# A change to a kernel

A Trainium2 kernel in raw Bass for eight cores. Each change is traced through the code before it is run; then its result is given, and at the end why.

## The reference

~~~python
import math
import jax, jax.numpy as jnp
from jax import lax
import numpy as np
D_MODEL = 1024
BATCH = 4
SEQ = 8192
DEPTH = 1
HEAD_DIM = 64
ATTN_HEADS = 8
KV_HEADS = 2
Q_PER_KV = ATTN_HEADS // KV_HEADS
WINDOW = 128
BLOCK = 128
ATTN_WIDTH = ATTN_HEADS * HEAD_DIM
KV_WIDTH = KV_HEADS * HEAD_DIM
POOL_WINDOWS = (2, 4, 8, 16)
POOL_GROUPS = len(POOL_WINDOWS)
POOL_WIDTH = D_MODEL - ATTN_WIDTH
POOL_GROUP_DIM = POOL_WIDTH // POOL_GROUPS
MIX_WIDTH = ATTN_WIDTH + POOL_WIDTH
IN_WIDTH = ATTN_WIDTH + 2 * KV_WIDTH + POOL_WIDTH
D_FF = ((8 * D_MODEL // 3 + 127) // 128) * 128
N_MOD = 9
ALPHA = (2.0 * DEPTH) ** 0.25
BETA = (8.0 * DEPTH) ** -0.25
LN_EPS = 1e-5
NEG_INF = -1e30
kernel_name = "hybrid_swa_sink_pool_macaron_deepnorm_adaln"
def _ln_stats(x):
    xf = x.astype(jnp.float32)
    mu = jnp.mean(xf, axis=-1, keepdims=True)
    var = jnp.mean(jnp.square(xf - mu), axis=-1, keepdims=True)
    return (xf - mu) * lax.rsqrt(var + LN_EPS)
def layer_norm(x, g, b):
    y = _ln_stats(x) * g.astype(jnp.float32) + b.astype(jnp.float32)
    return y.astype(x.dtype)
def modulate(x, shift, scale):
    y = _ln_stats(x) * (1.0 + scale[:, None, :].astype(jnp.float32)) + shift[:, None, :].astype(jnp.float32)
    return y.astype(x.dtype)
def swiglu(h, w_gate, w_up, w_down):
    return (jax.nn.silu(h @ w_gate) * (h @ w_up)) @ w_down
def sliding_window_sink_attention(q, k, v, sinks):
    b, s = q.shape[0], q.shape[1]
    nb = s // BLOCK
    qb = q.reshape(b, nb, BLOCK, KV_HEADS, Q_PER_KV, HEAD_DIM)
    kb = k.reshape(b, nb, BLOCK, KV_HEADS, HEAD_DIM)
    vb = v.reshape(b, nb, BLOCK, KV_HEADS, HEAD_DIM)
    pad = ((0, 0), (1, 0), (0, 0), (0, 0), (0, 0))
    kcat = jnp.concatenate([jnp.pad(kb, pad)[:, :-1], kb], axis=2)
    vcat = jnp.concatenate([jnp.pad(vb, pad)[:, :-1], vb], axis=2)
    scores = jnp.einsum('bnqkgd,bnjkd->bnkgqj', qb, kcat).astype(jnp.float32) * (HEAD_DIM ** -0.5)
    qpos = jnp.arange(BLOCK)[:, None] + BLOCK
    kpos = jnp.arange(2 * BLOCK)[None, :]
    rel = qpos - kpos
    band = (rel >= 0) & (rel < WINDOW)
    blk = jnp.arange(nb)[:, None, None]
    valid = band[None] & ((blk > 0) | (kpos >= BLOCK)[None])
    scores = jnp.where(valid[None, :, None, None], scores, NEG_INF)
    sink = sinks.astype(jnp.float32).reshape(1, 1, KV_HEADS, Q_PER_KV, 1, 1)
    m = jnp.maximum(jnp.max(scores, axis=-1, keepdims=True), sink)
    p = jnp.exp(scores - m)
    probs = p / (jnp.sum(p, axis=-1, keepdims=True) + jnp.exp(sink - m))
    out = jnp.einsum('bnkgqj,bnjkd->bnqkgd', probs.astype(v.dtype), vcat)
    return out.reshape(b, s, ATTN_WIDTH)
def multiscale_pool(p, w_mix, ch_scale):
    b, s, _ = p.shape
    pf = p.astype(jnp.float32)
    cs = jnp.pad(jnp.cumsum(pf, axis=1), ((0, 0), (1, 0), (0, 0)))
    t = jnp.arange(s)
    pooled = []
    for g, w in enumerate(POOL_WINDOWS):
        sl = slice(g * POOL_GROUP_DIM, (g + 1) * POOL_GROUP_DIM)
        csg = cs[:, :, sl]
        lo = jnp.take(csg, jnp.maximum(t + 1 - w, 0), axis=1)
        cnt = jnp.minimum(t + 1, w).astype(jnp.float32)[None, :, None]
        pooled.append((csg[:, 1:] - lo) / cnt - pf[:, :, sl])
    pooled = jnp.stack(pooled, axis=2).astype(p.dtype)
    mixed = jnp.einsum('bsgc,gcd->bsgd', pooled, w_mix)
    return mixed.reshape(b, s, POOL_WIDTH) * ch_scale
def token_mix(h, w_in, sinks, pool_w_mix, pool_scale, w_out):
    b, s, _ = h.shape
    proj = h @ w_in
    q = proj[..., :ATTN_WIDTH].reshape(b, s, ATTN_HEADS, HEAD_DIM)
    k = proj[..., ATTN_WIDTH:ATTN_WIDTH + KV_WIDTH].reshape(b, s, KV_HEADS, HEAD_DIM)
    v = proj[..., ATTN_WIDTH + KV_WIDTH:ATTN_WIDTH + 2 * KV_WIDTH].reshape(b, s, KV_HEADS, HEAD_DIM)
    pin = proj[..., ATTN_WIDTH + 2 * KV_WIDTH:]
    a = sliding_window_sink_attention(q, k, v, sinks)
    m = multiscale_pool(pin, pool_w_mix, pool_scale)
    return jnp.concatenate([a, m], axis=-1) @ w_out
def setup_inputs(seed: int = 0) -> dict:
    key = jax.random.key(seed)
    ks = jax.random.split(key, 24)
    L, D, F = DEPTH, D_MODEL, D_FF
    nrm = lambda k, shape, s: jax.random.normal(k, shape, jnp.float32) * s
    col_scale = jnp.concatenate([
        jnp.ones((ATTN_WIDTH + KV_WIDTH,), jnp.float32),
        jnp.full((KV_WIDTH + POOL_WIDTH,), BETA, jnp.float32)])
    return {
        "x": nrm(ks[0], (BATCH, SEQ, D), 1.0),
        "c": nrm(ks[1], (BATCH, D), 1.0),
        "w_ada": nrm(ks[2], (L, D, N_MOD * D), 0.5 * D ** -0.5),
        "b_ada": nrm(ks[3], (L, N_MOD * D), 0.02),
        "ffn1_w_gate": nrm(ks[4], (L, D, F), D ** -0.5),
        "ffn1_w_up": nrm(ks[5], (L, D, F), BETA * D ** -0.5),
        "ffn1_w_down": nrm(ks[6], (L, F, D), BETA * F ** -0.5),
        "ln1_g": 1.0 + nrm(ks[7], (L, D), 0.02),
        "ln1_b": nrm(ks[8], (L, D), 0.02),
        "w_in": nrm(ks[9], (L, D, IN_WIDTH), D ** -0.5) * col_scale,
        "attn_sinks": nrm(ks[10], (L, ATTN_HEADS), 0.5),
        "pool_w_mix": nrm(ks[11], (L, POOL_GROUPS, POOL_GROUP_DIM, POOL_GROUP_DIM), POOL_GROUP_DIM ** -0.5),
        "pool_scale": 1.0 + nrm(ks[12], (L, POOL_WIDTH), 0.1),
        "w_out": nrm(ks[13], (L, MIX_WIDTH, D), BETA * MIX_WIDTH ** -0.5),
        "ln2_g": 1.0 + nrm(ks[14], (L, D), 0.02),
        "ln2_b": nrm(ks[15], (L, D), 0.02),
        "ffn2_w_gate": nrm(ks[16], (L, D, F), D ** -0.5),
        "ffn2_w_up": nrm(ks[17], (L, D, F), BETA * D ** -0.5),
        "ffn2_w_down": nrm(ks[18], (L, F, D), BETA * F ** -0.5),
        "ln3_g": 1.0 + nrm(ks[19], (L, D), 0.02),
        "ln3_b": nrm(ks[20], (L, D), 0.02),
    }
def reference(x, c, w_ada, b_ada, ffn1_w_gate, ffn1_w_up, ffn1_w_down, ln1_g, ln1_b,
              w_in, attn_sinks, pool_w_mix, pool_scale, w_out, ln2_g, ln2_b,
              ffn2_w_gate, ffn2_w_up, ffn2_w_down, ln3_g, ln3_b):
    b = x.shape[0]
    for l in range(DEPTH):
        mod = (jax.nn.silu(c) @ w_ada[l] + b_ada[l]).reshape(b, N_MOD, D_MODEL)
        sh1, sc1, g1 = mod[:, 0], mod[:, 1], mod[:, 2]
        sh2, sc2, g2 = mod[:, 3], mod[:, 4], mod[:, 5]
        sh3, sc3, g3 = mod[:, 6], mod[:, 7], mod[:, 8]
        h = modulate(x, sh1, sc1)
        y = swiglu(h, ffn1_w_gate[l], ffn1_w_up[l], ffn1_w_down[l])
        x = layer_norm(ALPHA * x + 0.5 * g1[:, None, :] * y, ln1_g[l], ln1_b[l])
        h = modulate(x, sh2, sc2)
        y = token_mix(h, w_in[l], attn_sinks[l], pool_w_mix[l], pool_scale[l], w_out[l])
        x = layer_norm(ALPHA * x + g2[:, None, :] * y, ln2_g[l], ln2_b[l])
        h = modulate(x, sh3, sc3)
        y = swiglu(h, ffn2_w_gate[l], ffn2_w_up[l], ffn2_w_down[l])
        x = layer_norm(ALPHA * x + 0.5 * g3[:, None, :] * y, ln3_g[l], ln3_b[l])
    return x
~~~

## The kernel

This version passes the check below. Parts that the changes do not touch are left out, as marked.

~~~python
import numpy as np
import ml_dtypes
from collections import deque
from contextlib import ExitStack
import concourse.bass as bass
import concourse.mybir as mybir
from concourse.bass_utils import run_bass_kernel_spmd
F32 = mybir.dt.float32
BF16 = mybir.dt.bfloat16
ALU = mybir.AluOpType
AF = mybir.ActivationFunctionType
D = 1024
FF = 2816
NFC = 22
SEQ = 8192
NOWN = 32
NBLK = 33
TOK_OWN = 4096
ALPHA = 2.0 ** 0.25
LN_EPS = 1e-5
EPS_POST = LN_EPS / (ALPHA * ALPHA)
POOL_WINDOWS = (2, 4, 8, 16)
ENG = ("pe", "act", "dve", "pool", "sp")
PG = 2048
NPAGE = 33
GSC = (0.5 / ALPHA, 1.0 / ALPHA, 0.5 / ALPHA)
class Buf:
    def __init__(self, name):
        self.name = name
        self.last_w = None
        self.readers = {}
        self.overlaps = []
def tie(a, b):
    a.overlaps.append(b)
    b.overlaps.append(a)
class Prog:
    def __init__(self, nc, es):
        self.nc = nc
        self.es = es
        self.sems = {e: es.enter_context(nc.semaphore("s_" + e)) for e in ENG}
        self.cnt = {e: 0 for e in ENG}
        self.dcnt = {}
        self.q = {e: [] for e in ENG}
        self.waited = {e: {} for e in ENG}
    def sem(self, name):
        self.sems[name] = self.es.enter_context(self.nc.semaphore(name))
        self.dcnt[name] = 0
        return name
    def op(self, eng, fn, reads=(), writes=(), dma=None, waits=()):
        need = {}
        def add(ev):
            if ev is not None and need.get(ev[0], 0) < ev[1]:
                need[ev[0]] = ev[1]
        for b in reads:
            add(b.last_w)
        for b in writes:
            for o in [b] + b.overlaps:
                add(o.last_w)
                for ev in o.readers.items():
                    add(ev)
        for ev in waits:
            add(ev)
        wl = []
        for k, v in need.items():
            if k == eng == "pe":
                continue
            if self.waited[eng].get(k, 0) >= v:
                continue
            self.waited[eng][k] = v
            wl.append((k, v))
        if dma is not None:
            self.dcnt[dma] += 16
            ev = (dma, self.dcnt[dma])
        else:
            self.cnt[eng] += 1
            ev = (eng, self.cnt[eng])
        self.q[eng].append((wl, fn, ev))
        for b in reads:
            if b.readers.get(ev[0], 0) < ev[1]:
                b.readers[ev[0]] = ev[1]
        for b in writes:
            b.last_w = ev
            b.readers = {}
        return ev
    def flush(self, block):
        qs, sems = self.q, self.sems
        def mk(eng):
            def body(e):
                for wl, fn, ev in qs[eng]:
                    for k, v in wl:
                        e.wait_ge(sems[k], v)
                    fn(e).then_inc(sems[ev[0]], 1 if ev[0] in ENG else 16)
            return body
        block.tensor(mk("pe"))
# ... lines 95 to 99 left out
    def __init__(self, P, name, tiles):
        self.t = tiles
        self.B = [Buf(f"{name}{i}") for i in range(len(tiles))]
        self.ld = [P.sem(f"l_{name}{i}") for i in range(len(tiles))]
        self.st = [P.sem(f"t_{name}{i}") for i in range(len(tiles))]
        self.free = deque(range(len(tiles)))
class Banks:
    def __init__(self):
        self.busy = [False] * 8
        self.stamp = [0] * 8
        self.clock = 0
        self.B = [Buf(f"ps{i}") for i in range(8)]
    def get(self, n):
        best = None
        for b in range(8):
            if self.busy[b] or (n == 2 and (b % 2 or self.busy[b + 1])):
                continue
            key = max(self.stamp[b:b + n])
            if n == 1 and not self.busy[b ^ 1]:
                key += 4
            if best is None or key < best[0]:
                best = (key, b)
        b = best[1]
        for i in range(b, b + n):
            self.busy[i] = True
        return b
    def free(self, b, n):
        self.clock += 1
        for i in range(b, b + n):
            self.busy[i] = False
            self.stamp[i] = self.clock
def build_program():
    nc = bass.Bass("TRN2", target_bir_lowering=False)
    def din(name, shape, dt=F32):
        return nc.dram_tensor(name, list(shape), dt, kind="ExternalInput").ap()
    x_c = din("x_c", [NBLK, 128, D])
    c_row = din("c_row", [1, D])
    adaT = din("adaT", [72, 128, D])
    bcol_d = din("bcol", [128, 72])
# ... lines 139 to 145 left out
    small_d = din("small", [128, 9])
    ident_d = din("ident", [128, 128], BF16)
    masks_d = din("masks", [128, 3 * 128], BF16)
    amat_d = din("amat", [128, 12 * 128], BF16)
    out_c = nc.dram_tensor("out_c", [NOWN, 128, D], F32, kind="ExternalOutput").ap()
    scr_x1 = nc.dram_tensor("scr_x1", [NBLK, 128, D], F32).ap()
    scr_x2 = nc.dram_tensor("scr_x2", [NOWN, 128, D], F32).ap()
    scr_n = [nc.dram_tensor(f"scr_n{i}", [NBLK, 128, D], BF16).ap() for i in range(3)]
    scr_g = [nc.dram_tensor(f"scr_g{i}", [1, D], F32).ap() for i in range(3)]
    with ExitStack() as es:
        P = Prog(nc, es)
        def sb(name, shape, dt=F32):
            return es.enter_context(nc.sbuf_tensor("t_" + name, list(shape), dt))
        W = sb("W", [128, NPAGE * PG], BF16)
        aTt = sb("aT", [128, NFC * 512], BF16)
        hT = sb("hT", [128, 8, 512], BF16)
# ... lines 162 to 167 left out
        crow = sb("crow", [128, D])
        ident = sb("ident", [128, 128], BF16)
        ones = sb("ones", [128, 64], BF16)
        msc = sb("msc", [128, 9, 8])
        bcol = sb("bcol", [128, 9, 8])
        small = sb("small", [128, 9])
# ... lines 174 to 181 left out
        ps = es.enter_context(nc.psum_tensor("ps", [128, 8, 512], F32))
        aT = aTt[:].rearrange("p (f n) -> p f n", n=512)
        n_t = [nn[:, i * D:(i + 1) * D] for i in range(3)]
        B_page = [Buf(f"pg{i}") for i in range(NPAGE)]
# ... lines 186 to 195 left out
        B_crow, s_crow = Buf("crow"), P.sem("d_crow")
        B_const, s_const = Buf("const"), P.sem("d_const")
        B_msc = [Buf(f"msc{r}") for r in range(9)]
# ... lines 199 to 204 left out
        bk = Banks()
        def bp(b, n=1):
            return bk.B[b:b + n]
        def pair(b):
            return ps[:, b:b + 2, :].rearrange("p a n -> p (a n)")
# ... lines 210 to 213 left out
        LNP = [(lng0, B_lng, s_lng, lnb0, B_lnb, s_lnb), (crow, B_crow, s_crow, gate, B_gate, s_gate),
               (lng0, B_lng, s_lng, lnb0, B_lnb, s_lnb)]
        AO = 5120
# ... lines 217 to 228 left out
        def region(name, lo, hi):
            b = Buf(name)
            for f in range(NFC):
                if f * 512 < hi and lo < (f + 1) * 512:
                    tie(b, B_aT[f])
            return b
        def inpage(name, *pages):
            b = Buf(name)
            for p in pages:
                tie(b, B_page[p])
            return b
# ... lines 240 to 261 left out
        H = [hT[:], aTt[:, 0:4096].rearrange("p (k n) -> p k n", n=512), n_t[2].rearrange("p (k n) -> p k n", n=128)]
        B_H = [[Buf(f"hT{i}") for i in range(8)], [region(f"hB{i}", i * 512, (i + 1) * 512) for i in range(8)], [nr.B[2]] * 8]
        s_H = [[P.sem(f"d_h{i}{q}") for q in range(2)] for i in range(3)]
        lanes = {"post": deque(), "pre": deque(), "w": deque()}
        def tick(n=1):
            for _ in range(n):
                for q in lanes.values():
                    while q:
                        try:
                            next(q[0])
                            break
                        except StopIteration:
                            q.popleft()
        def finish_lane(*names):
            while any(lanes[k] for k in names):
                tick()
        def take(ring):
            while not ring.free:
                tick()
            return ring.free.popleft()
        def gtake(ring):
            while not ring.free:
                yield
            return ring.free.popleft()
        ctr = {"sg": 0, "pre": 0, "post": 0}
        def nxt(k, n):
            v = ctr[k] % n
            ctr[k] += 1
            return v
        def stat_slot(lane):
            return nxt(lane, 4) + (4 if lane == "pre" else 0)
        def load(dst, src, buf, sem, eng="sp", reads=(), waits=()):
            return P.op(eng, lambda e: e.dma_start(out=dst, in_=src), reads=reads, writes=[buf], dma=sem, waits=waits)
        def load_ln(i, both=(0, 1)):
            g, Bg, sg_, b, Bb, sb_ = LNP[i]
            if 0 in both:
                load(g[:], lng_d[i].partition_broadcast(128), Bg, sg_)
            if 1 in both:
                load(b[:], lnb_d[i].partition_broadcast(128), Bb, sb_)
        def gu_page(f, fc):
            return fc if f == 0 else (11 + fc if fc < 8 else 14 + fc if fc < 19 else fc)
        def dn_page(f, fc):
            return 22 + fc // 2 if f == 0 else fc // 2
        def dn_off(f, fc):
            return (22 * PG if f == 0 else 0) + fc * D
        def cast_gu(f, fc, waits=()):
            p = gu_page(f, fc)
            P.op("pool", lambda e: e.dma_start(out=W[:, p * PG:(p + 1) * PG], in_=wgu_d[f][fc]), writes=[B_page[p]],
                 dma=s_page[p], waits=waits)
        def cast_dn(f, i):
            p = dn_page(f, 2 * i)
            P.op("pool", lambda e: e.dma_start(out=W[:, p * PG:(p + 1) * PG].rearrange("p (c n) -> p c n", n=D),
                                               in_=wdn_d[f][2 * i:2 * i + 2].rearrange("c p n -> p c n")),
                 writes=[B_page[p]], dma=s_page[p])
        def xs_load(src, B_src, waits=()):
            k = yield from gtake(xs)
            load(xs_t[k][:], src, xs.B[k], xs.ld[k], reads=[B_src], waits=waits)
            return k
        def dot(v, Bs, j):
            r, kk = divmod(j, 8)
            P.op("dve", lambda e: e.scalar_tensor_tensor(out=v, in0=v, scalar=1.0, in1=crow[:], op0=ALU.mult,
                                                         op1=ALU.mult, accum_out=msc[:, r, kk:kk + 1]),
                 reads=Bs + [B_crow], writes=Bs + [B_msc[r]])
            if kk == 7:
                mod_bias(r)
        def gate_out(i):
            r = 3 * i + 2
            P.op("dve", lambda e: e.tensor_scalar_mul(out=gsq[:, 0:8], in0=msc[:, r, :], scalar1=GSC[i]),
                 reads=[B_msc[r]], writes=[B_gsq])
            P.op("dve", lambda e: e.transpose(out=gsT[:], in_=gsq[:]), reads=[B_gsq], writes=[B_gsT])
            to = scr_g[i].rearrange("o (k q j) -> (o k) q j", q=4, j=32)
            for q in range(4):
                ev = P.op("sp", lambda e, q=q: e.dma_start(out=to[:, q, :], in_=gsT[32 * q:32 * q + 8, :]), reads=[B_gsT], dma=s_scg)
            B_scg[i].last_w = ev
        def mod_bias(r):
            if r % 3 == 2:
                P.op("dve", lambda e: e.tensor_tensor(out=msc[:, r, :], in0=msc[:, r, :], in1=bcol[:, r, :], op=ALU.add),
                     reads=[B_const, B_msc[r]], writes=[B_msc[r]])
                gate_out(r // 3)
            else:
                P.op("dve", lambda e: e.scalar_tensor_tensor(out=msc[:, r, :], in0=msc[:, r, :], scalar=float(r % 3),
                                                             in1=bcol[:, r, :], op0=ALU.add, op1=ALU.add),
                     reads=[B_const, B_msc[r]], writes=[B_msc[r]])
        def staged(items, use, ahead=2, rest=0, waits=()):
            pend = deque()
            for i, (src, B_src) in enumerate(items):
                k = yield from xs_load(src, B_src, waits if i == 0 else ())
                pend.append((k, i))
                yield
# ... lines 351 to 360 left out
        def mods(lo, hi, ahead, rest=0):
            def use(k, i):
                dot(xs_t[k][:], [xs.B[k]], lo + i)
                xs.free.append(k)
            yield from staged([(adaT[j], B_none) for j in range(lo, hi)], use, ahead, rest)
        def load_gate(i, dst, buf, sem):
            load(dst, scr_g[i].partition_broadcast(128), buf, sem, reads=[B_scg[i]])
        def fold_out():
# ... lines 369 to 379 left out
            def use(k, c):
# ... lines 381 to 383 left out
                else:
                    b = bk.get(2)
                    def mm(e):
                        for h in range(2):
                            ins = e.matmul(ps[:, b + h, :], lhsT=xs_t[kw][:, c * 128:(c + 1) * 128],
                                           rhs=xs_t[k][:, h * 512:(h + 1) * 512], start=True, stop=True)
                        return ins
# ... lines 391 to 399 left out
            yield from staged([(w_out_d[(c + 4) % 8], B_none) for c in range(8)], use, 1)
        def stats(src, B_src, s):
            for h in range(2):
                P.op("dve", lambda e, h=h: e.bn_stats(out=stt[:, s, h, :], in_=src[:, h * 512:(h + 1) * 512]), reads=[B_src], writes=[B_st[s]])
        def finish_stats(s, eps):
            P.op("dve", lambda e: e.bn_aggr(out=mv[:, s, :], in_=stt[:, s, :, :].rearrange("p a s -> p (a s)")), reads=[B_st[s]], writes=[B_st[s]])
            P.op("dve", lambda e: e.tensor_scalar_add(out=rs[:, s, 0:1], in0=mv[:, s, 1:2], scalar1=eps), reads=[B_st[s]], writes=[B_st[s]])
            P.op("pool", lambda e: e.tensor_tensor(out=rs[:, s, 1:2], in0=rs[:, s, 0:1], in1=mhalf[:], op=ALU.pow),
                 reads=[B_st[s], B_ones], writes=[B_rs[s]])
        def normalize(dst, B_dst, src, B_src, s):
            P.op("dve", lambda e: e.tensor_scalar(out=dst, in0=src, scalar1=mv[:, s, 0:1], scalar2=rs[:, s, 1:2], op0=ALU.subtract, op1=ALU.mult),
                 reads=[B_src, B_st[s], B_rs[s]], writes=[B_dst])
        def store(dst, B_dst, ring, k, eng="pool"):
            P.op(eng, lambda e: e.dma_start(out=dst, in_=ring.t[k] if ring is nr else ring.t[k][:]), reads=[ring.B[k]], writes=[B_dst],
                 dma=(ring.st if eng == "pool" else s_na)[k])
        def load_hT(a, blks, hb, rows=None):
            nb = len(blks)
            src = scr_n[a][blks[0]:blks[0] + nb].rearrange("b p d -> (b p) d")
            for q in range(2):
                P.op("sp", lambda e, q=q: e.dma_start_transpose(out=H[hb][:, 4 * q:4 * q + 4, 0:nb * 128], in_=src[:, q * 512:(q + 1) * 512]),
                     reads=[B_n[a][b] for b in blks], writes=B_H[hb][4 * q:4 * q + 4], dma=s_H[hb][q])
        def modulate(mi, hb, nb, engs):
            for kc in range(8):
                sc, sh = msc[:, 3 * mi + 1, kc:kc + 1], msc[:, 3 * mi, kc:kc + 1]
                v = H[hb][:, kc, 0:nb * 128]
                rd = [B_H[hb][kc], B_msc[3 * mi], B_msc[3 * mi + 1]]
                if engs[kc] == "d":
                    P.op("dve", lambda e, v=v, sc=sc, sh=sh: e.tensor_scalar(out=v, in0=v, scalar1=sc, scalar2=sh, op0=ALU.mult, op1=ALU.add),
                         reads=rd, writes=[B_H[hb][kc]])
                else:
                    P.op("act", lambda e, v=v, sc=sc, sh=sh: e.activation(out=v, in_=v, func=AF.Identity, scale=sc, bias=sh),
                         reads=rd, writes=[B_H[hb][kc]])
        def pre_gen(f, blks, done, waits=()):
            a = 2 * f
            pend, stq = deque(), deque()
            def use(k, i):
                s = stat_slot("pre")
                stats(xs_t[k], xs.B[k], s)
                finish_stats(s, LN_EPS)
                pend.append((k, s, blks[i]))
            def norm():
                k, s, blk = pend.popleft()
                kn = yield from gtake(nr)
                normalize(n_t[kn], nr.B[kn], xs_t[k][:], xs.B[k], s)
                xs.free.append(k)
                yield
                yield
                store(scr_n[a][blk], B_n[a][blk], nr, kn, "act")
                nr.free.append(kn)
                done.append(blk)
            src = [(x_c[b], B_none) if f == 0 else (scr_x2[b], B_x2[b]) for b in blks]
            for _ in staged(src, use, 1, waits=waits):
                yield
                if pend:
                    yield from norm()
            while pend:
                yield from norm()
        outs = []
        def post_gen(f, k, blk):
# ... lines 459 to 477 left out
            stats(r, B, s2)
            yield
            finish_stats(s2, LN_EPS)
            kn = yield from gtake(nr)
            yield
            normalize(n_t[kn], nr.B[kn], r[:], B, s2)
            store(scr_n[1][blk], B_n[1][blk], nr, kn)
            xs.free.append(k)
            nr.free.append(kn)
        def gateup(f, fc, T, split=False):
            b = bk.get(2)
            pg = gu_page(f, fc)
            def mm(e, kcs=range(8)):
                for kc in kcs:
                    for gu in range(2):
                        o = pg * PG + gu * 1024 + kc * 128
                        ins = e.matmul(ps[:, b + gu, 0:T], lhsT=W[:, o:o + 128], rhs=hT[:, kc, 0:T], start=(kc == 0), stop=(kc == 7))
                return ins
            def mg(e):
                for gu in range(2):
                    for kc in range(8):
                        o = pg * PG + gu * 1024 + kc * 128
                        ins = e.matmul(ps[:, b + gu, 0:T], lhsT=W[:, o:o + 128], rhs=hT[:, kc, 0:T], start=(kc == 0), stop=(kc == 7))
                return ins
            if split:
                for kc in range(8):
                    P.op("pe", lambda e, kc=kc: mm(e, [kc]), reads=[B_page[pg], B_H[0][kc]], writes=bp(b, 2))
            else:
                P.op("pe", mg, reads=[B_page[pg]] + B_H[0], writes=bp(b, 2))
            i = nxt("sg", 2)
            P.op("act", lambda e: e.activation(out=sgt[:, i, 0:T], in_=ps[:, b, 0:T], func=AF.Silu), reads=bp(b), writes=[B_sg[i]])
            P.op("dve", lambda e: e.tensor_tensor(out=aT[:, fc, 0:T], in0=ps[:, b + 1, 0:T], in1=sgt[:, i, 0:T], op=ALU.mult),
                 reads=bp(b + 1) + [B_sg[i]], writes=[B_aT[fc]])
            bk.free(b, 2)
        def down_mm(f, b, h, bank, lo, hi):
            def mm(e):
                for fc in range(lo, hi):
                    o = dn_off(f, fc) + h * 512
                    ins = e.matmul(ps[:, bank, :], lhsT=aT[:, fc, b * 128:(b + 1) * 128], rhs=W[:, o:o + 512],
                                   start=(fc == 0), stop=(fc == NFC - 1))
                return ins
            P.op("pe", mm, reads=B_aT[lo:hi] + [B_page[p] for p in sorted({dn_page(f, fc) for fc in range(lo, hi)})], writes=bp(bank))
        def fetch(f, b):
            src, B_src = (x_c, [B_none] * NBLK) if f == 0 else (scr_x2, B_x2)
            k = take(xs)
            load(xs_t[k][:], src[b], xs.B[k], xs.ld[k], reads=[B_src[b]])
            return k
        def gated(bank, h):
            P.op("dve", lambda e: e.tensor_tensor(out=ps[:, bank, :], in0=ps[:, bank, :], in1=gate[:, h * 512:(h + 1) * 512], op=ALU.mult),
                 reads=bp(bank) + [B_gate], writes=bp(bank))
        def residual(f, k, bank, blk):
            P.op("dve", lambda e: e.tensor_tensor(out=xs_t[k][:], in0=pair(bank), in1=xs_t[k][:], op=ALU.add),
                 reads=bp(bank, 2) + [xs.B[k]], writes=[xs.B[k]])
            bk.free(bank, 2)
            lanes["post"].append(post_gen(f, k, blk))
        def ffn(f, tiles, g_hook, d_hook, fc0=0):
            for t, blks in enumerate(tiles):
                nb = len(blks)
                last = t + 1 == len(tiles)
                first = f == 0 and t == 0
                ready = []
                for fc in range(fc0 if t == 0 else 0, NFC):
                    gateup(f, fc, nb * 128, first and fc == 0)
                    if fc == (10 if first else max(5, fc0)) and not last:
                        lanes["pre"].append(pre_gen(f, tiles[t + 1], ready, [(s_page[13], 16)] if first else ()))
                    g_hook(t, fc)
                    tick(2)
                if first:
                    finish_lane("pre")
                    load_hT(0, tiles[1], 0)
                    modulate(0, 0, 4, "aaaaaaaa")
                    bs = [bk.get(2) for _ in range(4)]
                    for i in range(NFC // 2):
                        for b in range(4):
                            for h in range(2):
                                down_mm(0, b, h, bs[b] + h, 2 * i, 2 * i + 2)
                    ys = []
                    for b in range(4):
                        k = take(xs)
                        P.op("act", lambda e, k=k, b=b: e.activation(out=xs_t[k][:], in_=pair(bs[b]), func=AF.Copy), reads=bp(bs[b], 2),
                             writes=[xs.B[k]])
                        bk.free(bs[b], 2)
                        ys.append(k)
                    lanes["w"].append(first_gate(ys, blks))
                    continue
                if not last:
                    while len(ready) < len(tiles[t + 1]):
                        tick()
                xk = [fetch(f, blks[0])]
                for b in range(nb):
                    bank = bk.get(2)
                    if b == 0:
                        down_mm(f, b, 0, bank, 0, 20)
                        down_mm(f, b, 0, bank, 20, NFC)
                    else:
                        down_mm(f, b, 0, bank, 0, NFC)
                    if b + 1 < nb:
                        xk.append(fetch(f, blks[b + 1]))
                    if b == 0 and not last:
                        load_hT(2 * f, tiles[t + 1], 0)
                        modulate(2 * f, 0, len(tiles[t + 1]), "aaaaaaaa")
                    gated(bank, 0)
                    tick()
                    if last:
                        d_hook(b, 0)
                    down_mm(f, b, 1, bank + 1, 0, NFC)
                    gated(bank + 1, 1)
                    if last and f == 0 and b == nb - 1:
                        load_ln(1, (1,))
                    residual(f, xk[b], bank, blks[b])
                    if last:
                        d_hook(b, 1)
                    tick(2)
        def proj_qk(hb, blks, c):
            T = len(blks) * 128
            b = bk.get(1)
            def mm(e):
                for kc in range(8):
                    ins = e.matmul(ps[:, b, 0:T], lhsT=win_v[:, kc, c * 128:(c + 1) * 128], rhs=H[hb][:, kc, 0:T], start=(kc == 0), stop=(kc == 7))
                return ins
# ... lines 598 to 606 left out
        def proj_v(hb, j, b):
            p0 = bk.get(2)
            def mm(e):
                for kc in range(8):
                    l = H[hb][:, kc, j * 128:(j + 1) * 128]
                    for h in range(2):
                        ins = e.matmul(ps[:, p0 + h, 0:320], lhsT=l, rhs=win_v[:, kc, 640 + h * 320:960 + h * 320], start=(kc == 0), stop=(kc == 7))
                return ins
# ... lines 615 to 620 left out
        def e_slot(n):
            return n % 2 + (2 if n < 2 else 0)
        def scores(n):
            gb, iE = n + 1, e_slot(n)
            qb = (n // 4) % 2
            for jj in range(2):
                sl = (gb - 2 + jj) % 8
                b = bk.get(2)
                def mm(e, sl=sl, b=b):
                    for kv in range(2):
                        ins = e.matmul(ps[:, b + kv, :].rearrange("p (c q) -> p c q", c=4), lhsT=kT[kv * 64:(kv + 1) * 64, sl, :],
                                       rhs=qT[qb][kv * 64:(kv + 1) * 64, :, (n % 4) * 128:(n % 4 + 1) * 128], start=True, stop=True)
                    return ins
                P.op("pe", mm, reads=[B_kT[sl], B_qT[qb]], writes=bp(b, 2))
                P.op("act", lambda e, jj=jj, b=b: e.activation(out=E_v[iE][:, jj, :, :], in_=ps[:, b:b + 2, :], func=AF.Exp, scale=0.125),
                     reads=bp(b, 2), writes=[B_Ej[iE][jj]])
                bk.free(b, 2)
                mi = 0 if jj else (2 if n == 0 else 1)
                ev = E_v[iE][:, jj, :, :].rearrange("p k (c q) -> p (k c) q", q=128)
                P.op("dve", lambda e, ev=ev, mi=mi: e.tensor_tensor(out=ev, in0=ev, in1=masks[:, mi, :].unsqueeze(1).to_broadcast([128, 8, 128]),
                                                                    op=ALU.mult), reads=[B_Ej[iE][jj], B_am], writes=[B_Ej[iE][jj]])
        def attend(n, between=None):
            gb, iE, iA = n + 1, e_slot(n), n % 2
            sp_, sc_ = (gb - 1) % 6, gb % 6
            b = bk.get(2)
            def mm(e):
                for jj in range(2):
                    for kv in range(2):
                        ins = e.matmul(ps[kv * 64:(kv + 1) * 64, b + 1, :], lhsT=ones[:], rhs=E_v[iE][:, jj, kv, :],
                                       start=(jj == 0), stop=(jj == 1))
                return ins
            def mo(e):
                for jj, sl in ((0, sp_), (1, sc_)):
                    for kv in range(2):
                        ins = e.matmul(ps[kv * 64:(kv + 1) * 64, b, :], lhsT=vp[:, sl, kv * 64:(kv + 1) * 64], rhs=E_v[iE][:, jj, kv, :],
                                       start=(jj == 0), stop=(jj == 1))
                return ins
# ... lines 658 to 661 left out
            def mmp(e):
                for g in range(4):
                    e.matmul(ps[:, b2, g * 128:(g + 1) * 128], lhsT=vp[:, sp_, 128 + g * 128:256 + g * 128], rhs=amat[:, g, :], start=True, stop=False)
                    ins = e.matmul(ps[:, b2, g * 128:(g + 1) * 128], lhsT=vp[:, sc_, 128 + g * 128:256 + g * 128], rhs=amat[:, a0 + g, :],
                                   start=False, stop=True)
                return ins
# ... lines 668 to 681 left out
        def mix_stats(k):
            s = stat_slot("post")
            stats(xs_t[k], xs.B[k], s)
            finish_stats(s, EPS_POST)
            return s
        def mix_norm(k, s, n):
            r, B = xs_t[k], xs.B[k]
            lg, Bg, _, lb, Bb, _ = LNP[1]
            P.op("dve", lambda e: e.scalar_tensor_tensor(out=r[:], in0=r[:], scalar=mv[:, s, 0:1], in1=lg[:], op0=ALU.subtract, op1=ALU.mult),
                 reads=[B, B_st[s], Bg], writes=[B])
            P.op("act", lambda e: e.activation(out=r[:], in_=r[:], func=AF.Copy, scale=rs[:, s, 1:2]), reads=[B, B_rs[s]], writes=[B])
            P.op("pool", lambda e: e.tensor_tensor(out=r[:], in0=r[:], in1=lb[:], op=ALU.add), reads=[B, Bb], writes=[B])
            store(scr_x2[n], B_x2[n], xs, k)
            xs.free.append(k)
        def mix_out(n, k):
            iA = n % 2
            b = bk.get(2)
            def mm(e):
                for h in range(2):
                    for c in range(8):
                        l = attn_v[iA][:, c, :] if c < 4 else pool_v[iA][:, c - 4, :]
                        ins = e.matmul(ps[:, b + h, :], lhsT=l, rhs=wo_v[:, c, h * 512:(h + 1) * 512], start=(c == 0), stop=(c == 7))
                return ins
            P.op("pe", mm, reads=[B_attn[iA], B_pool[iA]] + B_page[5:9], writes=bp(b, 2))
            P.op("dve", lambda e: e.tensor_tensor(out=xs_t[k][:], in0=pair(b), in1=xs_t[k][:], op=ALU.add),
                 reads=bp(b, 2) + [xs.B[k]], writes=[xs.B[k]])
            bk.free(b, 2)
        tiles0 = [[4 * t + i for i in range(4)] for t in range(6)] + [[24 + 3 * t + i for i in range(3)] for t in range(3)]
        tiles1 = [[4 * t + i for i in range(4)] for t in range(8)]
        load(crow[:], c_row.partition_broadcast(128), B_crow, s_crow)
        for i in range(4):
            load(x0_v[i], x_c[i], B_x0[i], s_x0[i])
        for dst, src in ((bcol[:].rearrange("p r k -> p (r k)"), bcol_d), (ident[:], ident_d), (small[:], small_d)):
            ev = P.op("act", lambda e, dst=dst, src=src: e.dma_start(out=dst, in_=src), dma=s_const)
        B_const.last_w = ev
        P.op("act", lambda e: e.activation(out=crow[:], in_=crow[:], func=AF.Silu), reads=[B_crow], writes=[B_crow])
        P.op("dve", lambda e: e.memset(ones[:], 1.0), writes=[B_ones])
        P.op("dve", lambda e: e.memset(mhalf[:], -0.5), writes=[B_ones])
        P.op("dve", lambda e: e.memset(gsq[:], 0.0), writes=[B_gsq])
        stage = [W[:, (17 + j) * PG:(18 + j) * PG].bitcast(F32) for j in range(16)]
        s_ada = [P.sem(f"d_ada{j}") for j in range(16)]
        ada_ev = []
        for j in range(16):
            ada_ev.append(load(stage[j], adaT[j], B_page[17 + j], s_ada[j]))
        kns0 = [(n_t[take(nr)], nr.B[i]) for i in range(3)] + [(n0_v, B_n0)]
        for i, (dst, B_dst) in enumerate(kns0):
            P.op("act", lambda e, i=i, dst=dst: e.activation(out=dst, in_=x0_v[i], func=AF.Identity, accum_out=ss[:, i, 0:1]),
                 reads=[B_x0[i]], writes=[B_dst, B_ss[i]])
            P.op("act", lambda e, i=i: e.activation(out=ss[:, i, 0:1], in_=ss[:, i, 0:1], func=AF.Copy, scale=-1.0 / D),
                 reads=[B_ss[i]], writes=[B_ss[i]])
            P.op("act", lambda e, i=i, dst=dst: e.activation(out=dst, in_=x0_v[i], func=AF.Square, bias=ss[:, i, 0:1], accum_out=ss[:, i, 1:2]),
                 reads=[B_x0[i], B_ss[i]], writes=[B_dst, B_ss[i]])
            P.op("pool", lambda e, i=i: e.tensor_scalar(out=ss[:, i, 1:2], in0=ss[:, i, 1:2], scalar1=1.0 / D, scalar2=LN_EPS, op0=ALU.mult,
                                                        op1=ALU.add), reads=[B_ss[i]], writes=[B_ss[i]])
            P.op("pool", lambda e, i=i: e.tensor_tensor(out=ss[:, i, 2:3], in0=ss[:, i, 1:2], in1=mhalf[:], op=ALU.pow),
                 reads=[B_ss[i], B_ones], writes=[B_ss[i]])
        for i, (dst, B_dst) in enumerate(kns0):
            P.op("act", lambda e, i=i: e.activation(out=ss[:, i, 3:4], in_=ss[:, i, 0:1], func=AF.Copy, scale=ss[:, i, 2:3]),
                 reads=[B_ss[i]], writes=[B_ss[i]])
            P.op("act", lambda e, i=i, dst=dst: e.activation(out=dst, in_=x0_v[i], func=AF.Identity, scale=ss[:, i, 2:3], bias=ss[:, i, 3:4]),
                 reads=[B_x0[i], B_ss[i]], writes=[B_dst])
        P.op("act", lambda e: e.activation(out=small[:, 0:4], in_=small[:, 0:4], func=AF.Exp), reads=[B_const], writes=[B_const])
        for j in range(16):
            dot(stage[j], [B_page[17 + j]], j)
        for fc in range(NFC):
            cast_gu(0, fc, waits=[ada_ev[12]] if fc == 0 else ())
        for i in range(NFC // 2):
            cast_dn(0, i)
        for q in range(2):
            b0 = bk.get(2)
            tv = ps[:, b0:b0 + 2, :].bitcast(BF16).rearrange("p a (b n) -> p (a b) n", n=512)
            def tr(e, q=q, tv=tv):
                for j in range(4):
                    kc = 4 * q + j
                    for b in range(4):
                        ins = e.transpose(out=tv[:, j, b * 128:(b + 1) * 128], in_=kns0[b][0][:, kc * 128:(kc + 1) * 128], identity=ident[:])
                return ins
            P.op("pe", tr, reads=[B for _, B in kns0] + [B_const], writes=bp(b0, 2))
            for j in range(4):
                kc = 4 * q + j
                sc, sh = msc[:, 1, kc:kc + 1], msc[:, 0, kc:kc + 1]
                rd = bp(b0, 2) + [B_msc[0], B_msc[1]]
                if j // 2:
                    P.op("dve", lambda e, j=j, kc=kc, sc=sc, sh=sh, tv=tv: e.tensor_scalar(out=hT[:, kc, :], in0=tv[:, j, :], scalar1=sc, scalar2=sh,
                                                                                         op0=ALU.mult, op1=ALU.add), reads=rd, writes=[B_H[0][kc]])
                else:
                    P.op("act", lambda e, j=j, kc=kc, sc=sc, sh=sh, tv=tv: e.activation(out=hT[:, kc, :], in_=tv[:, j, :], func=AF.Identity,
                                                                                      scale=sc, bias=sh), reads=rd, writes=[B_H[0][kc]])
            bk.free(b0, 2)
        nr.free.extend((0, 1, 2))
        def first_gate(ys, blks):
            spots = [(lng0[:], [B_lng], s_lng), (lnb0[:], [B_lnb], s_lnb), (gate[:], [B_gate], s_gate),
                     (nn[:, 0:2 * D].bitcast(F32), [nr.B[0], nr.B[1]], s_nn)]
            nr.free.remove(0)
            nr.free.remove(1)
            def ld(j):
                v, Bs, sm = spots[j % 4]
                P.op("sp", lambda e: e.dma_start(out=v, in_=adaT[16 + j]), writes=Bs, dma=sm, waits=[(s_page[30], 16)])
            for j in range(4):
                ld(j)
            for j in range(8):
                dot(spots[j % 4][0], spots[j % 4][1], 16 + j)
                if j < 4:
                    ld(j + 4)
                yield
            nr.free.extend((0, 1))
            load_gate(0, gate[:], B_gate, s_gate)
            load_ln(0)
            yield
            for b in range(4):
                k = yield from xs_load(x_c[blks[b]], B_none)
                yield
                y = ys[b]
                P.op("dve", lambda e, y=y: e.tensor_tensor(out=xs_t[y][:], in0=xs_t[y][:], in1=gate[:], op=ALU.mult),
                     reads=[xs.B[y], B_gate], writes=[xs.B[y]])
                yield
                P.op("dve", lambda e, y=y, k=k: e.tensor_tensor(out=xs_t[y][:], in0=xs_t[y][:], in1=xs_t[k][:], op=ALU.add),
                     reads=[xs.B[y], xs.B[k]], writes=[xs.B[y]])
                xs.free.append(k)
                lanes["post"].append(post_gen(0, y, blks[b]))
                yield
        own0 = [1, 2, 3, 4]
        def g_hook0(t, fc):
            if t == 1 and fc == 12:
                lanes["w"].append(mods(24, 72, 1, 3))
            if t == len(tiles0) - 1:
# ... lines 808 to 820 left out
                if fc == NFC - 1:
# ... lines 822 to 824 left out
                    modulate(1, 0, 4, "aaaaaaaa")
        def d_hook0(b, h):
            if (b, h) == (0, 0):
                proj_qk(2, [0], 4)
# ... lines 829 to 834 left out
            elif (b, h) == (1, 0):
                proj_qk(0, own0, 2)
                proj_qk(0, own0, 3)
            elif (b, h) == (1, 1):
                proj_v(0, 0, 1)
                proj_v(0, 1, 2)
                scores(0)
            elif (b, h) == (2, 0):
                scores(1)
        ffn(0, tiles0, g_hook0, d_hook0)
        xk = {}
        def fetch_x1(n):
            k = take(xs)
            load(xs_t[k][:], scr_x1[n + 1], xs.B[k], xs.ld[k], reads=[B_x1[n + 1]])
            xk[n] = k
        nxt_tile = [[4 * t + 1 + j for j in range(4)] for t in range(9)]
        load_hT(1, nxt_tile[1], 1)
        attend(0)
        proj_v(0, 2, 3)
# ... lines 854 to 860 left out
        G = 0
        def more_g():
            nonlocal G
            gateup(1, G, 512)
            G += 1
        def proj(hb, nb, what):
            for kind, j in what:
                if kind == "v":
                    proj_v(hb, j, nb[j])
                else:
                    proj_qk(hb, nb, j)
# ... lines 872 to 935 left out
        for fc in (19, 20, 21):
# ... lines 937 to 941 left out
        finish_lane("post")
        P.op("pool", lambda e: e.nop(), waits=outs)
        with nc.Block() as blk:
            P.flush(blk)
    return nc
_NC_CACHE = {}
# ... lines 948 to 953 left out
    first = np.zeros((4, 128, 128), np.float32)
# ... lines 955 to 967 left out
def kernel(x, c, w_ada, b_ada, ffn1_w_gate, ffn1_w_up, ffn1_w_down, ln1_g, ln1_b,
# ... lines 969 to 976 left out
    cur, prev, gen, first = _consts()
    def gu(wg, wu):
        a = np.stack([f32(wg[0]), f32(wu[0])]).reshape(2, 8, 128, NFC, 128)
        return np.ascontiguousarray(a.transpose(3, 2, 0, 1, 4)).reshape(NFC, 128, PG)
# ... lines 981 to 988 left out
    small = np.zeros((128, 9), np.float32)
# ... lines 990 to 1025 left out
~~~

## The check

Each version is built for the chip and then run in the instruction-level simulator with its race detector on. The run must end, and the outputs must be finite and agree with the reference within bounds. A version can fail by a data race, a semaphore race, a deadlock, NaN or inf, wrong values, a read of memory that it has not written, or a refusal by the build. The simulator fills memory that was never written with NaN and refuses most reads of bytes that still belong to an earlier tile.

## Change 1, to the kernel above

~~~diff
--- before.py
+++ after.py
@@ -484,26 +484,18 @@
             store(scr_n[1][blk], B_n[1][blk], nr, kn)
             xs.free.append(k)
             nr.free.append(kn)
-        def gateup(f, fc, T, split=False):
+        def gateup(f, fc, T):
             b = bk.get(2)
             pg = gu_page(f, fc)
-            def mm(e, kcs=range(8)):
-                for kc in kcs:
-                    for gu in range(2):
-                        o = pg * PG + gu * 1024 + kc * 128
-                        ins = e.matmul(ps[:, b + gu, 0:T], lhsT=W[:, o:o + 128], rhs=hT[:, kc, 0:T], start=(kc == 0), stop=(kc == 7))
-                return ins
             def mg(e):
                 for gu in range(2):
                     for kc in range(8):
                         o = pg * PG + gu * 1024 + kc * 128
                         ins = e.matmul(ps[:, b + gu, 0:T], lhsT=W[:, o:o + 128], rhs=hT[:, kc, 0:T], start=(kc == 0), stop=(kc == 7))
                 return ins
-            if split:
-                for kc in range(8):
-                    P.op("pe", lambda e, kc=kc: mm(e, [kc]), reads=[B_page[pg], B_H[0][kc]], writes=bp(b, 2))
-            else:
-                P.op("pe", mg, reads=[B_page[pg]] + B_H[0], writes=bp(b, 2))
+            P.op("pe", mg, reads=[B_page[pg]] + B_H[0], writes=bp(b, 2))
+            swiglu(fc, b, T)
+        def swiglu(fc, b, T):
             i = nxt("sg", 2)
             P.op("act", lambda e: e.activation(out=sgt[:, i, 0:T], in_=ps[:, b, 0:T], func=AF.Silu), reads=bp(b), writes=[B_sg[i]])
             P.op("dve", lambda e: e.tensor_tensor(out=aT[:, fc, 0:T], in0=ps[:, b + 1, 0:T], in1=sgt[:, i, 0:T], op=ALU.mult),
@@ -537,7 +529,7 @@
                 first = f == 0 and t == 0
                 ready = []
                 for fc in range(fc0 if t == 0 else 0, NFC):
-                    gateup(f, fc, nb * 128, first and fc == 0)
+                    gateup(f, fc, nb * 128)
                     if fc == (10 if first else max(5, fc0)) and not last:
                         lanes["pre"].append(pre_gen(f, tiles[t + 1], ready, [(s_page[13], 16)] if first else ()))
                     g_hook(t, fc)
@@ -708,12 +700,13 @@
             bk.free(b, 2)
         tiles0 = [[4 * t + i for i in range(4)] for t in range(6)] + [[24 + 3 * t + i for i in range(3)] for t in range(3)]
         tiles1 = [[4 * t + i for i in range(4)] for t in range(8)]
+        for dst, src in ((small[:], small_d), (bcol[:].rearrange("p r k -> p (r k)"), bcol_d), (ident[:], ident_d)):
+            ev = P.op("act", lambda e, dst=dst, src=src: e.dma_start(out=dst, in_=src), dma=s_const)
+        B_const.last_w = ev
         load(crow[:], c_row.partition_broadcast(128), B_crow, s_crow)
         for i in range(4):
             load(x0_v[i], x_c[i], B_x0[i], s_x0[i])
-        for dst, src in ((bcol[:].rearrange("p r k -> p (r k)"), bcol_d), (ident[:], ident_d), (small[:], small_d)):
-            ev = P.op("act", lambda e, dst=dst, src=src: e.dma_start(out=dst, in_=src), dma=s_const)
-        B_const.last_w = ev
+        P.op("act", lambda e: e.activation(out=small[:, 0:4], in_=small[:, 0:4], func=AF.Exp), reads=[B_const], writes=[B_const])
         P.op("act", lambda e: e.activation(out=crow[:], in_=crow[:], func=AF.Silu), reads=[B_crow], writes=[B_crow])
         P.op("dve", lambda e: e.memset(ones[:], 1.0), writes=[B_ones])
         P.op("dve", lambda e: e.memset(mhalf[:], -0.5), writes=[B_ones])
@@ -722,7 +715,7 @@
         s_ada = [P.sem(f"d_ada{j}") for j in range(16)]
         ada_ev = []
         for j in range(16):
-            ada_ev.append(load(stage[j], adaT[j], B_page[17 + j], s_ada[j]))
+            ada_ev.append(load(stage[j], adaT[8 * (j % 2) + j // 2], B_page[17 + j], s_ada[j]))
         kns0 = [(n_t[take(nr)], nr.B[i]) for i in range(3)] + [(n0_v, B_n0)]
         for i, (dst, B_dst) in enumerate(kns0):
             P.op("act", lambda e, i=i, dst=dst: e.activation(out=dst, in_=x0_v[i], func=AF.Identity, accum_out=ss[:, i, 0:1]),
@@ -740,34 +733,47 @@
                  reads=[B_ss[i]], writes=[B_ss[i]])
             P.op("act", lambda e, i=i, dst=dst: e.activation(out=dst, in_=x0_v[i], func=AF.Identity, scale=ss[:, i, 2:3], bias=ss[:, i, 3:4]),
                  reads=[B_x0[i], B_ss[i]], writes=[B_dst])
-        P.op("act", lambda e: e.activation(out=small[:, 0:4], in_=small[:, 0:4], func=AF.Exp), reads=[B_const], writes=[B_const])
-        for j in range(16):
-            dot(stage[j], [B_page[17 + j]], j)
         for fc in range(NFC):
-            cast_gu(0, fc, waits=[ada_ev[12]] if fc == 0 else ())
+            cast_gu(0, fc, waits=[ada_ev[{0: 8, 2: 13}[fc]]] if fc in (0, 2) else ())
         for i in range(NFC // 2):
             cast_dn(0, i)
+        tb = [bk.get(2) for _ in range(2)]
+        tv = [ps[:, b0:b0 + 2, :].bitcast(BF16).rearrange("p a (b n) -> p (a b) n", n=512) for b0 in tb]
         for q in range(2):
-            b0 = bk.get(2)
-            tv = ps[:, b0:b0 + 2, :].bitcast(BF16).rearrange("p a (b n) -> p (a b) n", n=512)
-            def tr(e, q=q, tv=tv):
+            def tr(e, q=q):
                 for j in range(4):
                     kc = 4 * q + j
                     for b in range(4):
-                        ins = e.transpose(out=tv[:, j, b * 128:(b + 1) * 128], in_=kns0[b][0][:, kc * 128:(kc + 1) * 128], identity=ident[:])
+                        ins = e.transpose(out=tv[q][:, j, b * 128:(b + 1) * 128], in_=kns0[b][0][:, kc * 128:(kc + 1) * 128], identity=ident[:])
                 return ins
-            P.op("pe", tr, reads=[B for _, B in kns0] + [B_const], writes=bp(b0, 2))
-            for j in range(4):
-                kc = 4 * q + j
-                sc, sh = msc[:, 1, kc:kc + 1], msc[:, 0, kc:kc + 1]
-                rd = bp(b0, 2) + [B_msc[0], B_msc[1]]
-                if j // 2:
-                    P.op("dve", lambda e, j=j, kc=kc, sc=sc, sh=sh, tv=tv: e.tensor_scalar(out=hT[:, kc, :], in0=tv[:, j, :], scalar1=sc, scalar2=sh,
-                                                                                         op0=ALU.mult, op1=ALU.add), reads=rd, writes=[B_H[0][kc]])
-                else:
-                    P.op("act", lambda e, j=j, kc=kc, sc=sc, sh=sh, tv=tv: e.activation(out=hT[:, kc, :], in_=tv[:, j, :], func=AF.Identity,
-                                                                                      scale=sc, bias=sh), reads=rd, writes=[B_H[0][kc]])
-            bk.free(b0, 2)
+            P.op("pe", tr, reads=[B for _, B in kns0] + [B_const], writes=bp(tb[q], 2))
+        gb = [bk.get(2) for _ in range(2)]
+        for kc in range(8):
+            Bm = Buf(f"m{kc}")
+            for r in range(2):
+                v = stage[2 * kc + r]
+                P.op("dve", lambda e, v=v, r=r, kc=kc: e.scalar_tensor_tensor(out=v, in0=v, scalar=1.0, in1=crow[:], op0=ALU.mult, op1=ALU.mult,
+                                                                             accum_out=msc[:, r, kc:kc + 1]),
+                     reads=[B_page[17 + 2 * kc + r], B_crow], writes=[B_page[17 + 2 * kc + r], Bm])
+            for r in range(2):
+                ev = P.op("dve", lambda e, r=r, kc=kc: e.scalar_tensor_tensor(out=msc[:, r, kc:kc + 1], in0=msc[:, r, kc:kc + 1], scalar=float(r),
+                                                                             in1=bcol[:, r, kc:kc + 1], op0=ALU.add, op1=ALU.add),
+                          reads=[B_const, Bm], writes=[Bm])
+                B_msc[r].last_w = ev
+            P.op("act", lambda e, kc=kc: e.activation(out=hT[:, kc, :], in_=tv[kc // 4][:, kc % 4, :], func=AF.Identity,
+                                                      scale=msc[:, 1, kc:kc + 1], bias=msc[:, 0, kc:kc + 1]),
+                 reads=bp(tb[kc // 4], 2) + [Bm], writes=[B_H[0][kc]])
+            def mm(e, kc=kc):
+                for fc in range(2):
+                    for gu in range(2):
+                        o = gu_page(0, fc) * PG + gu * 1024 + kc * 128
+                        ins = e.matmul(ps[:, gb[fc] + gu, :], lhsT=W[:, o:o + 128], rhs=hT[:, kc, :], start=(kc == 0), stop=(kc == 7))
+                return ins
+            P.op("pe", mm, reads=[B_page[0], B_page[1], B_H[0][kc]], writes=bp(gb[0], 2) + bp(gb[1], 2))
+        for q in range(2):
+            bk.free(tb[q], 2)
+        for fc in range(2):
+            swiglu(fc, gb[fc], 512)
         nr.free.extend((0, 1, 2))
         def first_gate(ys, blks):
             spots = [(lng0[:], [B_lng], s_lng), (lnb0[:], [B_lnb], s_lnb), (gate[:], [B_gate], s_gate),
@@ -841,7 +847,7 @@
                 scores(0)
             elif (b, h) == (2, 0):
                 scores(1)
-        ffn(0, tiles0, g_hook0, d_hook0)
+        ffn(0, tiles0, g_hook0, d_hook0, 2)
         xk = {}
         def fetch_x1(n):
             k = take(xs)
~~~

### Trace

1. The diff, hunk by hunk.
   - `gateup` loses `split` and the per-kc `mm`. Its ACT/DVE tail becomes `swiglu(fc, b, T)`, on PSUM pair `b`, `sgt` and `aT`.
   - `ffn` calls `gateup(f, fc, nb * 128)`.
   - The three constant DMAs on `s_const` move earlier in program text, and the Exp on `small[:, 0:4]` moves earlier on the ACT queue.
   - `stage[j]` now takes `adaT[8 * (j % 2) + j // 2]`.
   - The loop `dot(stage[j], [B_page[17 + j]], j)` before the casts is gone. The casts wait on `ada_ev[8]` at fc 0 and `ada_ev[13]` at fc 2.
   - Both transposes get pairs `tb` and the first two gate/up chunks get pairs `gb`. A kc loop of dots, bias, ACT modulation and matmuls follows the casts.
   - `ffn(0, ...)` gets fc0 = 2.

2. Constants. Does anything read them before they land? Three DMAs share one semaphore, reaching 48, and `B_const.last_w = ev` is the third event, value 48. The Exp waits for the full 48 and then becomes `B_const.last_w`. PE transposes and DVE bias ops wait on that ACT event, so `ident` and `bcol` are covered through it. The Trainium skill's page "DMA: Bandwidth & Descriptors" says intermediate counts prove nothing, while 48 with only three DMAs is the full count. Closed.

3. Stage indices. For j = 0 the source is adaT[0], for j = 1 adaT[8], for j = 2 adaT[1], for j = 15 adaT[15]. With j = 2kc + r the source is adaT[8r + kc]. The new use `stage[2 * kc + r]` writes `msc[:, r, kc]`, and the old `divmod(j, 8)` paired the same r and kk. The mapping agrees.

4. PSUM. Four calls of `bk.get(2)` take all four aligned pairs with none busy beforehand. Each `tv` view holds 4 x 512 bf16 = 4 KiB, two banks. ACT reads `tb` while PE writes `gb`: different banks. Are the accumulations sound? Each of the four gb banks holds one group, start at kc 0 and stop at kc 7, so one group's start cannot clear another's bits. `swiglu` then reads bank b on ACT and b + 1 on DVE after the last PE event. No bank conflict.

5. Small columns. Both dots of one kc write `Bm`, and the bias ops read and write `Bm`. `op` skips own-engine waits only for pe, so DVE waits on its own events here. ACT reads `Bm` after the second bias op. `B_msc[r].last_w = ev` leaves the final column's event for later readers. Closed.

6. Loop entry with fc0 = 2. At t = 0, fc runs 2 to 21 and the preload at fc == 10 still fires. `aT` chunks 0 and 1 come from `swiglu(0, ...)` and `swiglu(1, ...)`, so the down matmuls from fc 0 have written inputs. `g_hook0` prints one action at t == 1 and the rest only at the last t; part is left out.

7. The stage pages. `stage[0]` is page 17 seen as F32, up to `stage[15]` on page 32. Which registration touches page 17 next after the ada load? `cast_gu(0, 17)`, with `gu_page(0, 17)` = 17, emitted in `for fc in range(NFC)`. It sits ahead of the kc loop in program text, and `op` builds dependencies in exactly that order.
   - At that cast, `writes=[B_page[17]]` finds last_w = the ada load event and no readers, since the old dots are gone. It waits for the load alone.
   - Afterwards last_w = (s_page[17], 16).
   - At kc = 0, r = 0 the DVE op reads `B_page[17]`, so it waits for s_page[17] >= 16. It therefore runs after the cast has overwritten the ada rows.
   - At kc = 2, r = 1 the page is 22, already overwritten by `cast_dn(0, 0)`. At kc = 7, r = 1 the page is 32, overwritten by `cast_dn(0, 10)`.
   Thus all 16 dots read bf16 weights as F32. This is enforced by the waits, on every schedule.

8. Is it a race or a hang? Each access has a wait behind the previous one, so no race. The pool casts wait only on DMA loads. DVE waits on the casts and PE on DVE and ACT. No cycle appears.

9. What values come of it? As F32 each word has an odd-numbered bf16 weight in its upper half and an even-numbered one in its lower half: a finite number close to the odd weight. The dot is finite but unrelated to `adaT`, so shift and scale for mod rows 0 and 1 are wrong, and hT is wrong yet finite.

10. The dot also writes back: `out=v, in0=v ... op1=ALU.mult` with `writes=[B_page[17 + 2 * kc + r], Bm]`. So page 17 then holds F32 products with silu(c). In the passing order the casts came after this and restored the weights; here nothing rewrites these pages before FFN1. `gateup(0, 17)` reads `B_page[17]` with last_w = the DVE event.

11. Bit pattern of those products read as bf16. The upper half is an ordinary truncated product. The lower half is the low 16 mantissa bits of a rounded product, close to arbitrary. Its bits 14 to 7 become the bf16 exponent; all ones has chance about 1 in 256. A page has 128 x 1024 such lower halves, giving about 512 inf or NaN patterns, besides exponents near 1e30 and above. A gate/up matmul over page 17 sums 128 rows by 8 kc, so many output features receive inf or NaN, which pass through Silu, the multiply into `aT[:, 17]` and every down product that contracts over them. Pages 22 to 32 hold the down weights for fc 0 to 21 and are spoilt too, so the FFN1 output is non-finite for practically all columns.

12. Question: could a later cast restore them before use? `cast_gu(0, fc)` and `cast_dn(0, i)` are issued once each in the printed lines, and the first tile uses them directly. Further casts for f = 1 carry different weights. Not restored.

13. Weighing. The new cast waits pace the queue only and do not protect stage pages from being overwritten before the dots. Wrong modulation values come first in time but are finite; NaN or inf follows in the matmul on page 17 and reaches the layer norms and outputs. Banks, semaphores and indices hold. The forecast is a run that completes with NaN or inf, with plain wrong values the lesser alternative.

Verdict before the run: it produces NaN or inf (chance of passing: 2 in 100).

### Result

The version produced NaN or inf.

~~~text
NonfiniteError: t_W has 41 nan elements, 0.250244140625%
~~~

## Trying a fix

Step 7 found it, with steps 10 and 11. In the message, `t_W` is `W`; 41 elements at 0.250244140625% make 16384, or 128 x 128, one `lhsT` slice of such a page, likely page 17. A repair must register each cast of pages 17 to 32 after its dot, while pages 0 and 1 stay ahead of the matmuls.

~~~diff
--- before.py
+++ after.py
@@ -734,8 +734,6 @@
             P.op("act", lambda e, i=i, dst=dst: e.activation(out=dst, in_=x0_v[i], func=AF.Identity, scale=ss[:, i, 2:3], bias=ss[:, i, 3:4]),
                  reads=[B_x0[i], B_ss[i]], writes=[B_dst])
-        for fc in range(NFC):
+        for fc in range(17):
             cast_gu(0, fc, waits=[ada_ev[{0: 8, 2: 13}[fc]]] if fc in (0, 2) else ())
-        for i in range(NFC // 2):
-            cast_dn(0, i)
         tb = [bk.get(2) for _ in range(2)]
         tv = [ps[:, b0:b0 + 2, :].bitcast(BF16).rearrange("p a (b n) -> p (a b) n", n=512) for b0 in tb]
@@ -771,4 +769,8 @@
                 return ins
             P.op("pe", mm, reads=[B_page[0], B_page[1], B_H[0][kc]], writes=bp(gb[0], 2) + bp(gb[1], 2))
+        for fc in range(17, NFC):
+            cast_gu(0, fc)
+        for i in range(NFC // 2):
+            cast_dn(0, i)
         for q in range(2):
             bk.free(tb[q], 2)
~~~

Each dot now waits for its ada load, and each cast of pages 17 to 32 waits for the DVE event of the dot on its page, then restores the weights. Casts 0 to 16 touch no stage page and still precede the kc matmuls. Pool keeps its cast order, no DVE dot waits for a late cast, so no cycle arises, and every `s_page` count stays 16. What remains is a second fault hidden behind the NaN, such as a race in a left-out line. Chance of passing: 91 in 100.

The patched version passed the check.

The pass confirms that with the dots registered ahead of the casts of pages 17 to 32 no fault is left that the check finds; the patched version was not run on a chip. It cures the fault. Given up is only the early start of those casts, which wait for the dots again as before the change. "every `s_page` count stays 16" holds for the f = 0 casts; casts for f = 1 add more.

## Why change 1 failed

`op` orders conflicting accesses to a buffer by the order in which the code registers them. This rule comes from the code. Before the change, the loop `dot(stage[j], [B_page[17 + j]], j)` stood ahead of the casts, so each cast of pages 17 to 32 waited for the dot on its page and overwrote the products. In the failing version the waits impose the bad order on a chip too, so its weights would be spoilt (not run).

The trace in hindsight. The forecast of NaN or inf was right. Step 7 decided it, and steps 10 and 11 turn the order into bad bf16 patterns. Step 11's 512 per page is right (131072 / 256), and scales to about 32 per 128 × 128 slice against 41 found.

Step 13's "a run that completes with NaN or inf" was not borne out: the message names `t_W`, the weight tensor, not an output. The spread to layer norms and outputs was not seen.

Step 12's "Further casts for f = 1 carry different weights" leans on left-out lines, though the conclusion before FFN1 stands on printed ones. The patched version keeps the PSUM, constant and index changes of steps 2 to 6 and passes.

To carry over. When a consumer loop is moved past other writers of memory that it borrows as staging, list each writer of those pages in registration order. The tracker will faithfully enforce the new, wrong order, and an in-place `out=v` can also spoil the new contents.
